# A change to a kernel

A Trainium2 kernel in raw Bass. Each change is traced through the code before it is run; then its result is given, and at the end why.

## The inputs

From the reference program:

~~~python
D_MODEL = 1024
BATCH = 1
SEQ = 2048
DEPTH = 1
HEAD_DIM = 64
MIX_WIDTH = D_MODEL
FOX_HEADS = (MIX_WIDTH // 2) // HEAD_DIM
SWA_Q_HEADS = (MIX_WIDTH // 2) // HEAD_DIM
SWA_KV_HEADS = 2
SWA_GROUP = SWA_Q_HEADS // SWA_KV_HEADS
WINDOW = 128
Q_BLOCK = 128
ROPE_THETA = 10000.0
RMS_EPS = 1e-6
FOX_W = FOX_HEADS * HEAD_DIM
SWA_W = SWA_Q_HEADS * HEAD_DIM
SWA_KV_W = SWA_KV_HEADS * HEAD_DIM
IN_SIZES = (FOX_W, FOX_W, FOX_W, FOX_HEADS, FOX_W, SWA_W, SWA_KV_W, SWA_KV_W, SWA_W)
IN_WIDTH = FOX_W * 4 + FOX_HEADS + SWA_W * 2 + SWA_KV_W * 2
N_META = 16
MIX_WIDTH_2 = D_MODEL
ATTN_WIDTH = MIX_WIDTH_2 // 2
HGRN_WIDTH = MIX_WIDTH_2 - ATTN_WIDTH
ATTN_HEADS = 8
ATTN_HEAD_DIM = ATTN_WIDTH // ATTN_HEADS
KV_RANK = 128
IDX_HEADS = 4
IDX_DIM = 64
TOPK_MAX = 256
HGRN_EXPAND = 128
HGRN_HEADS = HGRN_WIDTH // HGRN_EXPAND
HGRN_CHUNK = 64
REL_BUCKETS = 32
REL_MAX_DIST = 128
DN_ALPHA = (2 * DEPTH) ** 0.25
DN_BETA = (8 * DEPTH) ** -0.25
EPS = 1e-6
def setup_inputs(seed=0):
    out = dict(first_inputs(seed))
    for name, value in second_inputs(seed + 1).items():
        if name != "x":
            out[name + "_2"] = value
    return out
def setup_inputs(seed=0):
    import zlib
    import numpy as np
    out = dict(_drawn_inputs(seed))
    spreads = {}
    factors = {'sinks': 8.0,
     'meta_tokens_2': 6.66,
     'rel_bias_2': 8.0,
     'kv_norm_g_2': 8.0,
     'hgrn_norm_g_2': 2.851,
     'ln_b_2': 2.676}
    for name, (base, spread) in spreads.items():
        noise = np.random.default_rng([zlib.crc32(name.encode()), seed]).standard_normal(out[name].shape)
        drawn = base * np.exp(spread * noise) if base else spread * noise
        out[name] = __import__('jax').numpy.asarray(drawn.astype(out[name].dtype))
    for name, factor in factors.items():
        out[name] = (out[name] * factor).astype(out[name].dtype)
    return out
~~~

## The kernel

This version passes the check below. Parts that the changes do not touch are left out, as marked.

~~~python
import numpy as np
from contextlib import ExitStack
import concourse.bass as bass
from concourse import mybir
F32 = mybir.dt.float32
F32R = mybir.dt.float32r
BF16 = mybir.dt.bfloat16
I32 = mybir.dt.int32
ALU = mybir.AluOpType
ACT = mybir.ActivationFunctionType
AX = mybir.AxisListType
ds = bass.ds
P = 128
S = 2048
D = 1024
NT = S // P
DC = D // P
NMETA = 16
E = NMETA + S
NEG = -1.0e30
class Tally:
    def __init__(self, eng, sem):
        self.eng, self.sem, self.at, self.lap, self.base = eng, sem, 0, 0, 0
    def up(self, ins):
        ins.then_inc(self.sem, 1)
        self.at += 1
        return ins
# ... lines 28 to 34 left out
        self.at = self.base + self.per * laps
# ... lines 36 to 38 left out
    def sb(self, name, shape, dt=F32):
        return self.own.enter_context(self.nc.sbuf_tensor(name, shape, dt))
    def ps(self, name, shape, dt=F32):
        return self.own.enter_context(self.nc.psum_tensor(name, shape, dt))
    def sem(self, name):
        self.used.append(self.nc.alloc_semaphore(name=name))
        return self.used[-1]
# ... lines 46 to 225 left out
        self.before = before
# ... lines 227 to 236 left out
def stage_project(nc, used, tag, hT, w, jobs):
# ... lines 238 to 240 left out
    with ExitStack() as own:
# ... lines 242 to 280 left out
        def extent(job, q):
            wide = job.width * (2 if job.twice else 1)
            if q == job.full:
                at = slice(S, S + NMETA)
                return (wide, NMETA, at) if job.transposed else (NMETA, wide, at)
            if job.transposed:
                return wide, 512, slice(q * 512, (q + 1) * 512)
            return P, wide, slice(q * P, (q + 1) * P)
# ... lines 289 to 297 left out
        def _(gp):
            def split(job, n, pl):
# ... lines 300 to 303 left out
                gp.sem_inc(s_tick, 1)
# ... lines 305 to 369 left out
def make_masks(gp, own_, ident, mask_diag=None, mask_prev=None):
    own_.up(gp.memset(ident, 0.0))
    own_.settle()
    own_.up(gp.affine_select(out=ident, in_=ident, compare_op=ALU.not_equal, fill=1.0, base=0,
                             pattern=[[-1, P]], channel_multiplier=1))
    for mk, op_base in ((mask_diag, 0), (mask_prev, 1)):
        if mk is None:
            continue
        own_.up(gp.memset(mk, 0.0))
        own_.settle()
        if op_base == 0:
            own_.up(gp.affine_select(out=mk, in_=mk, compare_op=ALU.is_ge, fill=NEG, base=0,
                                     pattern=[[-1, P]], channel_multiplier=1))
        else:
            own_.up(gp.affine_select(out=mk, in_=mk, compare_op=ALU.is_gt, fill=NEG, base=0,
                                     pattern=[[1, P]], channel_multiplier=-1))
    own_.settle()
def stage_window(nc, used, FW, RW, positions, inv_freq, b_fgate, sinks, cum2, OB):
# ... lines 388 to 392 left out
    with ExitStack() as own:
# ... lines 394 to 413 left out
        T = m.sb("TW", [P, 2, 5, P])
# ... lines 415 to 439 left out
        s_T = m.sem("w_transposes_copied")
# ... lines 441 to 458 left out
        def _(sp):
# ... lines 460 to 462 left out
            sp.dma_start(freq[:], inv_freq.to_broadcast([P, 32])).then_inc(s_in, 16)
            sp.dma_start(bf[:], b_fgate.to_broadcast([P, H])).then_inc(s_in, 16)
            sp.dma_start(snk[:], sinks.to_broadcast([P, H])).then_inc(s_in, 16)
# ... lines 466 to 478 left out
        def _(gp):
# ... lines 480 to 482 left out
            for z in range(2):
                gp.tensor_copy(mask4[:, z], maskf[:])
                gp.tensor_copy(mask0[:, z, 1, :], maskf[:, 1, :])
                last = gp.memset(mask0[:, z, 0, :], NEG)
            own_.up(last)
            own_.up(gp.memset(T[:, 1, 4, :], 0.0))
# ... lines 489 to 491 left out
            def rope(n, par, first):
                if not isinstance(n, int):
                    gp.wait_ge(s_tr, n * 2 - 2)
                c_ = cos[:, ds(n, 1), :].to_broadcast([P, 10, 32])
                s_ = sin[:, ds(n, 1), :].to_broadcast([P, 10, 32])
# ... lines 497 to 499 left out
                for z, (a, b, op) in enumerate(((x1, x2, ALU.subtract), (x2, x1, ALU.add))):
                    gp.sem_inc(s_tick, 1)
# ... lines 502 to 523 left out
        def _(act):
# ... lines 525 to 531 left out
            act.activation(fe[:], fa[:], ACT.Exp, scale=-1.0).then_inc(s_act, 1)
            act.wait_ge(s_act, 1)
            act.activation(fl[:], fe[:], ACT.Ln, bias=1.0).then_inc(s_flog, 1)
# ... lines 535 to 538 left out
            def exps(n, g, par):
# ... lines 540 to 544 left out
                for j in range(4):
                    act.activation(pr[:, g, j], pS[:, g, j], ACT.Exp, bias=nm[:, g, j:j + 1], scale=0.125,
# ... lines 547 to 560 left out
        def _(v):
# ... lines 562 to 565 left out
            own_.up(v.tensor_tensor(ang[:], pos[:].unsqueeze(2).to_broadcast([P, NT, 32]),
                                    freq[:].unsqueeze(1).to_broadcast([P, NT, 32]), ALU.mult))
# ... lines 568 to 584 left out
            own_.up(v.tensor_tensor(f_row[:], f_row[:], bf[:].unsqueeze(1).to_broadcast([P, NT, H]), ALU.add))
# ... lines 586 to 602 left out
            def copy_T(n, par):
                v.wait_ge(s_tr, n * 2 + 1)
                v.tensor_copy(T[:, par, 0:4, :], pT[:]).then_inc(s_T, 1)
                v.wait_ge(s_tr, n * 2 + 2)
                v.tensor_copy(T[:, par, 4, :], pT[:, 0, :]).then_inc(s_T, 1)
# ... lines 608 to 620 left out
            def finish(n, g, par):
# ... lines 622 to 632 left out
                v.tensor_tensor(ob[:, par, g, :].rearrange("p (j d) -> p j d", d=HD),
                                pO[:, 0:4 * HD].rearrange("p (j d) -> p j d", d=HD),
                                rden[:, g, :].unsqueeze(2).to_broadcast([P, 4, HD]), ALU.mult).then_inc(s_ob, 1)
# ... lines 636 to 661 left out
        def _(pe):
# ... lines 663 to 671 left out
            def turn_over(n, par):
                pe.wait_ge(s_rot, n + 1)
                if not isinstance(n, int) or n >= 1:
                    pe.wait_ge(s_T, n * 2)
# ... lines 676 to 678 left out
                pe.wait_ge(s_T, n * 2 + 1)
                pe.transpose(pT[:, 0, :], rot[:, par, 4].rearrange("p b z c -> p (b z c)"), ident[:]).then_inc(s_tr, 1)
            def scores(n, g, par, first):
                s = n * 2 + g
                if g == 0:
                    pe.wait_ge(s_T, n * 2 + 2)
                if not isinstance(n, int) or n >= 1:
                    pe.wait_ge(s_ex, s - 1)
                half = slice(HD * g, HD * g + HD)
                for b in range(2):
                    pe.matmul(pS[:, g, 2 * b:2 * b + 2], lhsT=identb[:], rhs=(mask0 if first else mask4)[:],
                              start=True, stop=False, skip_group_check=True)
                for j in range(4):
                    for z, kp in ((0, 1 - par), (1, par)):
                        if first and z == 0:
                            continue
                        last = pe.matmul(pS[:, g, j, z, :], lhsT=T[half, par, j, :], rhs=T[half, kp, 4, :],
                                         start=False, stop=True, skip_group_check=True)
                last.then_inc(s_sc, 1)
# ... lines 698 to 719 left out
            scores(0, 0, 0, True)
            scores(0, 1, 0, True)
            values(0, 0, 0, True)
            turn_over(1, 1)
            scores(1, 0, 1, False)
            values(0, 1, 0, True)
            scores(1, 1, 1, False)
            values(1, 0, 1, False)
            with pe.Fori(1, NT // 2) as i:
                for par in range(2):
                    n = i * 2 + par
                    turn_over(n, par)
                    scores(n, 0, par, False)
                    values(n - 1, 1, 1 - par, False)
                    scores(n, 1, par, False)
# ... lines 735 to 737 left out
def stage_out(nc, used, tag, gated_T, part, gates, w_out, rows_in, rows_out, gate_row=None, ln=None, turned=False):
    HW = D // 2
    PASSES = ((0, 0), (0, 1), (1, 0))
    with ExitStack() as own:
# ... lines 742 to 788 left out
        def _(sp):
            if ln:
                for dst, src in ((gain, ln[0]), (offset, ln[1])):
                    sp.dma_start(dst[:], src.to_broadcast([P, D])).then_inc(s_c, 16)
# ... lines 793 to 855 left out
        def _(act):
# ... lines 857 to 871 left out
            def finish(n, b, r):
                if ln:
                    act.wait_ge(s_sum, n + 1)
                    act.activation(junk[:], tt[:, b, :], ACT.Square, bias=nmu[:, b:b + 1],
# ... lines 876 to 883 left out
        def _(v):
# ... lines 885 to 901 left out
            def finish(n, b, r):
                v.wait_ge(s_x[b], r * 16 + 16)
                one = slice(b, b + 1)
                v.wait_ge(s_st[b], r * 16)
                if ln:
                    v.wait_ge(s_y, n + 1)
                    own_.up(v.scalar_tensor_tensor(tt[:, b, :], xg[:, b, :], DN_ALPHA, pY[:, b, :], ALU.mult, ALU.add,
                                                   accum_out=mu[:, one]))
                    own_.settle()
                    own_.up(v.tensor_scalar(mu[:, one], mu[:, one], 1.0 / D, None, ALU.mult))
                    own_.settle()
                    v.tensor_scalar(nmu[:, one], mu[:, one], -1.0, None, ALU.mult).then_inc(s_sum, 1)
                v.wait_ge(s_ssq, n + 1)
                v.tensor_scalar(var[:, one], ssq[:, one], 1.0 / D, 1e-6, ALU.mult, ALU.add).then_inc(s_var, 1)
                v.wait_ge(s_std, n + 1)
                own_.up(v.reciprocal(rstd[:, one], std[:, one]))
                own_.settle()
                if ln:
                    own_.up(v.tensor_scalar(tt[:, b, :], tt[:, b, :], mu[:, one], rstd[:, one], ALU.subtract, ALU.mult))
# ... lines 921 to 924 left out
                else:
                    own_.up(v.scalar_tensor_tensor(tt[:, b, :], pY[:, b, :], rstd[:, one], gate_row[:],
# ... lines 927 to 932 left out
def stage_turn(nc, used, rows, meta, blocks, hT_meta, HT):
    NB = 4
    with ExitStack() as own:
# ... lines 936 to 995 left out
        def _(v):
# ... lines 997 to 999 left out
            for i in range(NT // NB):
                for j in range(NB):
                    at = slice(j * P, (j + 1) * P)
# ... lines 1003 to 1007 left out
def stage_recur(nc, used, QH, FH, FHm, IV, IVm, lb_raw, norm_g, RR):
# ... lines 1009 to 1011 left out
    with ExitStack() as own:
# ... lines 1013 to 1030 left out
        O, scale = m.sb("OG", [P, S]), m.sb("scaleG", [P, S])
# ... lines 1032 to 1058 left out
        def _(sp):
# ... lines 1060 to 1063 left out
            with sp.Fori(0, GH) as h:
                sp.wait_ge(s_qk, h)
                sp.sem_inc(s_tick[0], 1)
# ... lines 1067 to 1070 left out
                sp.sem_inc(s_tick[0], 1)
# ... lines 1072 to 1074 left out
        def _(gp):
# ... lines 1076 to 1088 left out
            for l, w in enumerate(LEVELS):
# ... lines 1090 to 1099 left out
                own_.up(gp.affine_select(out=view, in_=view, compare_op=ALU.is_gt, fill=0.0, base=w,
# ... lines 1101 to 1104 left out
            gp.sem_inc(s_const, 1)
# ... lines 1106 to 1132 left out
        def _(act):
            act.wait_ge(s_lb0, 1)
            act.activation(lexp[:], lp[:], ACT.Exp).then_inc(s_lb1, 1)
            with act.Fori(0, GH) as h:
# ... lines 1137 to 1150 left out
                for j in range(NI):
                    act.wait_ge(s_x, h * NI + j + 1)
                    at = slice(0, E) if j == 0 else slice(0, S)
# ... lines 1154 to 1168 left out
                act.activation(scale[:], pG[:].rearrange("p k c t -> p (k c t)"), ACT.Ln, bias=eps[:, 0:1], scale=1.0 / GD
                               ).then_inc(s_ln, 1)
                act.wait_ge(s_ln, h + 1)
                act.activation(scale[:], scale[:], ACT.Exp, scale=-0.5).then_inc(s_std, 1)
        @block.vector
        def _(v):
# ... lines 1175 to 1188 left out
            with v.Fori(0, GH) as h:
# ... lines 1190 to 1200 left out
                def difference(j):
                    v.wait_ge(s_z, h * NI + max(0, j - 2))
                    x = X[:, j % 3, :]
                    if j == 0:
                        c3 = lambda t: t[:, 0:S].rearrange("p (c k) -> p c k", k=P)
                        own_.up(v.tensor_tensor(c3(x), c3(b)[:, :, P - 1:P].to_broadcast([P, NT, P]), c3(b),
                                                ALU.subtract))
                        v.tensor_tensor(x[:, S:E], b[:, E - 1:E].to_broadcast([P, NMETA]), b[:, S:E], ALU.subtract
# ... lines 1209 to 1211 left out
                    else:
# ... lines 1213 to 1215 left out
                        ref = bb[:, :, 0, w - 1:w].to_broadcast([P, S // (2 * w), w])
                        own_.up(v.tensor_tensor(xb[:, :, 0, :], ref, bb[:, :, 0, :], ALU.subtract))
                        v.tensor_tensor(xb[:, :, 1, :], bb[:, :, 1, :], ref, ALU.subtract).then_inc(s_x, 1)
                def level(l):
                    for k in range(NG):
                        v.wait_ge(s_lv[k], h * (NL + 1) + l + 1)
                        v.sem_inc(s_tick[1], 1)
                        v.copy_predicated(AT[:, 4 * k:4 * k + 4, :],
                                          sel[:, l:l + 1, :].to_broadcast([P, 4, P]), pG[:, k]).then_inc(s_pc[k], 1)
# ... lines 1225 to 1249 left out
                v.sem_inc(s_tick[1], 1)
                v.scalar_tensor_tensor(O[:], O[:], gn[:, 0:1], scale[:], ALU.mult, ALU.mult).then_inc(s_res, 1)
                own_.leave(GH)
        @block.tensor
        def _(pe):
            pe.wait_ge(s_const, 1)
            with pe.Fori(0, GH) as h:
                def level(l, lhsT, rhs):
                    for k in range(NG):
                        pe.wait_ge(s_pc[k], h * (NL + 1) + l)
                        for c in range(4):
                            at = slice((4 * k + c) * P, (4 * k + c + 1) * P)
# ... lines 1262 to 1305 left out
TOPK = 256
# ... lines 1307 to 1310 left out
BAND = P + 96 + NMETA
# ... lines 1312 to 1329 left out
def stage_lift(nc, used, CK, CKm, kv_norm_g, w_uk, w_uv, rel_bias, tables, KT, VE, BVs):
    with ExitStack() as own:
# ... lines 1332 to 1334 left out
        scale = m.sb("scaleL", [P, 2, 512])
# ... lines 1336 to 1355 left out
        s_kst, s_vst, s_bst = ([m.sem(f"l_{n}_stored{b}") for b in range(2)] for n in ("keys", "values", "bias"))
        PIECES = [(at, min(512, E - at)) for at in range(0, E, 512)]
        KEYS = [(j, at, min(512, E - at)) for at in range(0, E, 512) for j in range(4)]
        def latent(t):
            return (NMETA, slice(0, NMETA)) if t == NT else (P, slice(NMETA + t * P, NMETA + (t + 1) * P))
# ... lines 1361 to 1387 left out
        def _(gp):
# ... lines 1389 to 1393 left out
            gp.sem_inc(s_const, 1)
        @block.vector
        def _(v):
# ... lines 1397 to 1402 left out
            for n, (at, wd) in enumerate(PIECES):
                v.wait_ge(s_std, n + 1)
                v.scalar_tensor_tensor(cT[:, at:at + wd], c[:, at:at + wd], g[:, 0:1], scale[:, n % 2, 0:wd],
# ... lines 1406 to 1418 left out
        def _(act):
# ... lines 1420 to 1423 left out
            for n, (at, wd) in enumerate(PIECES):
# ... lines 1425 to 1427 left out
                act.activation(scale[:, n % 2, 0:wd], pV[:, n % 2, 0:wd], ACT.Ln, bias=eps[:, 0:1], scale=1.0 / RANK
                               ).then_inc(s_ln, 1)
                act.wait_ge(s_ln, n + 1)
                act.activation(scale[:, n % 2, 0:wd], scale[:, n % 2, 0:wd], ACT.Exp, scale=-0.5).then_inc(s_std, 1)
# ... lines 1432 to 1508 left out
def stage_attend(nc, used, tag, QT, KT, VR, ZT, GT, cum2=None, rel=None):
# ... lines 1510 to 1514 left out
    with ExitStack() as own:
# ... lines 1516 to 1533 left out
        else:
# ... lines 1535 to 1540 left out
            bias = m.sb(n_("bias"), [P, 2, 3, BAND], F32R)
# ... lines 1542 to 1553 left out
        s_sc, s_ex, s_pv = m.sem(n_("scores")), m.sem(n_("probabilities")), m.sem(n_("values_summed"))
        s_ez, s_w, s_norm = m.sem(n_("gate_exponentials")), m.sem(n_("gate_weights")), m.sem(n_("output_gated"))
        s_st = [m.sem(n_(f"output_stored{b}")) for b in range(2)]
        if rel is not None:
            s_mk, s_bl, s_bias = m.sem(n_("masks_loaded")), [m.sem(n_(f"bias_loaded{b}")) for b in range(2)], m.sem(n_("bias_split"))
            s_mt = [m.sem(n_(f"mask_tile_loaded{k}")) for k in range(MR)]
        lower, upper = slice(0, HD), slice(HD, P)
# ... lines 1561 to 1580 left out
        def _(sp):
# ... lines 1582 to 1587 left out
            def load_side(h):
                b, cols_ = h % 2, slice(0, HD) if h % 2 == 0 else slice(HD, P)
# ... lines 1590 to 1616 left out
            if rel is not None:
                load_bias(0)
                for i in range(NT):
                    at = slice(OFF[i] + i * NMETA, OFF[i + 1] + (i + 1) * NMETA)
                    sp.dma_start(chosen[:, at], MK[:, at]).then_inc(s_mk, 16)
# ... lines 1622 to 1640 left out
        def _(gp):
            own_ = Tally(gp, s_gp)
            def step(ins):
                own_.up(ins)
                own_.settle()
# ... lines 1646 to 1659 left out
            if rel is None:
                step(gp.memset(maskf[:], 0.0))
                step(gp.affine_select(out=maskf[:, 0], in_=maskf[:, 0], compare_op=ALU.is_ge, fill=NEG, base=0,
                                      pattern=[[-1, P]], channel_multiplier=1))
                step(gp.affine_select(out=maskf[:, 1], in_=maskf[:, 1], compare_op=ALU.is_ge, fill=NEG, base=0,
# ... lines 1665 to 1668 left out
            gp.sem_inc(s_const, 1)
            def split_bias(h):
                b = h % 2
                gp.wait_ge(s_bl[b], 32 * (h // 2) + 32)
                gp.tensor_copy(bias[:, b, 0:2], biasf[:, b]).then_inc(s_bias, 1)
                gp.wait_ge(s_bias, 2 * h + 1)
                gp.tensor_tensor(bias[:, b, 2], biasf[:, b, 1], bias[:, b, 1].bitcast(F32), ALU.subtract).then_inc(s_bias, 1)
# ... lines 1676 to 1695 left out
        def _(pe):
            def max_scores(n):
# ... lines 1698 to 1713 left out
                if rel is not None and near(i, c, wd):
                    to, frm, k = near(i, c, wd)
                    last = pe.matmul(pM[:, n % 2, to:to + k], lhsT=ident_r[:], rhs=bias[:, b, 0, frm:frm + k],
# ... lines 1717 to 1725 left out
            def scores(u):
                h, j, kt = sw.units[u]
                b, B, k = h % 2, h * NJ + j, u % SR
                c0, nk = sw.first_col(j, kt), sw.keys(j, kt)
                if u == sw.unit0[B]:
                    pe.wait_ge(s_mr, B + 1)
                    if j == 0:
                        pe.wait_ge(s_split, 6 * h + 6)
                if u >= SR:
                    pe.wait_ge(s_ex, u - SR + 1)
                keys, queries = slice(kt * P, kt * P + nk), slice(j * QB4 + c0, (j + 1) * QB4)
                bank = pS[0:nk, k, c0:QB4]
                pe.matmul(bank, lhsT=KA[b][:, keys], rhs=QA[b][:, queries], start=True, stop=False)
                last = pe.matmul(bank, lhsT=KL[b][:, keys], rhs=QL[b][:, queries], start=False, stop=True)
                if rel is None and kt >= 4 * j:
                    last = pe.matmul(pS[:, k, c0:c0 + P], lhsT=identb[:], rhs=mask[:, 1], start=False, stop=True,
                                     skip_group_check=True)
                if rel is not None:
                    if near_turned(j, kt):
                        to, frm, wd = near_turned(j, kt)
                        for z in (1, 2):
                            pe.matmul(pS[0:nk, k, to:to + wd], lhsT=ident_r[:, 0:nk], rhs=bias[:, b, z, frm:frm + wd],
                                      start=False, stop=True, skip_group_check=True)
                    pe.wait_ge(s_mt[u % MR], 16 * (u // MR) + 16)
                    last = pe.matmul(bank, lhsT=identb[0:nk, 0:nk],
                                     rhs=mkt[0:nk, u % MR, c0 - mask_tile_col(j, kt):QB4 - mask_tile_col(j, kt)],
                                     start=False, stop=True, skip_group_check=True)
                last.then_inc(s_sc, 1)
# ... lines 1754 to 1766 left out
            for u in steps():
# ... lines 1768 to 1771 left out
                if 0 <= u < U:
                    scores(u)
# ... lines 1774 to 1776 left out
        def _(act):
# ... lines 1778 to 1782 left out
            def exps(u):
# ... lines 1784 to 1788 left out
                act.activation(PT[0:nk, u % PR, c0:QB4], pS[0:nk, u % SR, c0:QB4], ACT.Exp, scale=0.125
# ... lines 1790 to 1795 left out
            def gate(B):
# ... lines 1797 to 1800 left out
                act.activation(ez[den, B % 2], zz[den, B % 2], ACT.Exp, scale=-1.0).then_inc(s_ez, 1)
# ... lines 1802 to 1815 left out
        def _(v):
            own_ = Tally(v, s_dve)
            def take_max(n):
# ... lines 1819 to 1824 left out
                else:
# ... lines 1826 to 1828 left out
                    v.tensor_tensor_reduce(junk[:, n % 2, 0:wd], pM[:, n % 2, 0:wd], chosen[:, at:at + wd], 1.0, 3.0 * NEG,
# ... lines 1830 to 1849 left out
            def invert(B, z):
                out = halves(B // NJ)[0]
                at = slice(z * 2 * P, (z + 1) * 2 * P)
# ... lines 1853 to 1866 left out
            if rel is not None:
                v.wait_ge(s_mk, 16 * NT)
# ... lines 1869 to 1883 left out
def stage_choose(nc, used, blocks, hT_meta, HT, w, strips, QI, KW, MK, MKT):
    CH = 512
    FREE = TOPK // P
    NQ = NT - FREE
    BASE = OFF[FREE]
# ... lines 1889 to 1895 left out
                for q in ([2 * z, 2 * z + 1] + ([4] if z == 0 and s.meta is not None else []))]
    NP_ = len(products)
    ends_tile = {n: max(p for p, (m_, q) in enumerate(products) if m_ == n) for n in range(len(tiles))}
    ends_half = [max(p for p, (n, q) in enumerate(products) if n < len(strips) and q == b) for b in range(2)]
    units = [(i, c, pair) for i in range(FREE, NT) for c in range(-(-(i + 1) * P // CH)) for pair in range(2)]
    NU = len(units)
    unit_end = {i: max(u for u, (k, c, pair) in enumerate(units) if k == i) for i in range(FREE, NT)}
    def units_after(p):
        return range(min(NU, PER * p), min(NU, PER * (p + 1)))
    SCORED = -(-NU // PER)
    def taken_by(r):
        return min(NP_, SCORED + (21 * (r + 1)) // 10)
    GROUPS = [(i, kt) for i in range(NT) for kt in range(0, i + 2, 4)]
    def groups_of(i):
        return [n for n, (k, kt) in enumerate(GROUPS) if k == i]
    def group(i, kt):
        return range(kt, min(kt + 4, i + 2))
    def keys_of(i, kt):
        return NMETA if kt == i + 1 and i % 4 == 3 else P
    def turned_after(p):
        back = NP_ - 1 - p
        return [15 - back // 2 - 1] if back % 2 == 0 and 0 <= 14 - back // 2 else []
    with ExitStack() as own:
        m = Memory(nc, own, used)
        w_raw = m.sb("cw_raw", [P, 2, DC, P])
        w_part = [[m.sb(f"cw_{n}{b}", [P, DC, P], F32R) for b in range(2)] for n in ("hi", "lo")]
        stage = m.sb("cstage", [P, RING, CH])
        ident, causal = m.sb("identI", [P, P]), m.sb("causalI", [P, P])
        identb = m.sb("identbI", [P, P], BF16)
        wq = m.sb("wI", [P, NT, IH])
        wh = m.sb("whI", [P, NT, IH])
        x = m.sb("xI", [P, OFF[NT] - BASE])
        key, bit, cand, low, mask = (m.sb(n + "I", [P, NQ], I32) for n in ("key", "bit", "cand", "low", "msk"))
        ones = m.sb("onesbI", [P, NQ], I32)
        T, bias, count, want, quota = (m.sb(n + "I", [P, NQ]) for n in ("T", "bias", "count", "want", "quota"))
        mk_free = m.sb("mkfreeI", [P, FREE, NMETA + (FREE + 1) * P], BF16)
        k_parts = m.sb("kpartsI", [P, S], F32R)
        q_high, q_low = (m.sb(n, [P, 2, IH, P], F32R) for n in ("qhighI", "qlowI"))
        shared = m.sb("sharedI", [P, 6144])
        rl = shared[:, 0:4096].rearrange("p (s h k) -> p s h k", s=4, h=2)
# ... lines 1936 to 1942 stand in the diff
        s_raw = [m.sem(f"c_weights_loaded{b}") for b in range(2)]
        s_hi, s_split = m.sem("c_weights_high"), m.sem("c_weights_split")
        s_prod, s_evac = m.sem("c_product_done"), m.sem("c_product_staged")
        s_out = [m.sem(f"c_product_stored{k}") for k in range(RING)]
        s_blk = [[m.sem(f"c_block{b}_chunk{c}_loaded") for c in range(DC)] for b in range(2)]
        s_in, s_const, s_gp, s_dve, s_act = (m.sem("i_" + n) for n in (
            "weights_loaded", "constants", "pool_own", "dve_own", "act_own"))
        s_kin, s_ksplit, s_qsplit = m.sem("i_keys_loaded"), m.sem("i_keys_split"), m.sem("i_queries_split")
        s_qin = [m.sem(f"i_queries_loaded{b}") for b in range(2)]
        s_wt, s_wc = m.sem("i_weights_turned"), m.sem("i_weights_copied")
# ... lines 1953 to 1958 stand in the diff
            return x[:, OFF[i] - BASE:OFF[i + 1] - BASE]
        def mk(i):
            if i < FREE:
                return mk_free[:, i]
            return scores(i).bitcast(BF16)
        def extent(n, q):
            return (NMETA, slice(S, S + NMETA)) if q == 4 else (CH, slice(q * CH, (q + 1) * CH))
        def stores_through(n):
            return sum(len(group(*g)) for g in GROUPS[n % 4:n + 1:4])
        block = own.enter_context(nc.Block())
        @block.sync
        def _(sp):
            sp.dma_start(w_T, KW[ID:ID + IH, :]).then_inc(s_in, 16)
            for half in range(2):
                sp.dma_start(k_raw[half * ID:(half + 1) * ID, :], KW[0:ID, :]).then_inc(s_kin, 16)
            def load_weights(n):
                if n >= 2:
                    sp.wait_ge(s_split, n - 1)
                first = tiles[n][1].first
                sp.dma_start(w_raw[:, n % 2], wv[:, :, first:first + P]).then_inc(s_raw[n % 2], 16)
            def store_product(p):
                n, q = products[p]
                z, strip = tiles[n]
                wd, at = extent(n, q)
                sp.wait_ge(s_evac, p + 1)
                dest = strip.meta if q == 4 else strip.dest[:, at]
                sp.dma_start(dest, stage[:, p % RING, 0:wd]).then_inc(s_out[p % RING], 16)
            def load_block(b):
                sp.wait_ge(s_prod, ends_half[b] + 1)
                for c in range(DC):
                    for part in range(2):
                        sp.dma_start(blocks[part][b][:, c, :].bitcast(F32), HT[part, b, :, c, :]).then_inc(s_blk[b][c], 16)
            def store_mask(i):
                n, at = NMETA + (i + 1) * P, OFF[i] + i * NMETA
                sp.wait_ge(s_mk, i + 1)
                sp.dma_start(MK[:, at:at + n], mk(i)[:, 0:n]).then_inc(s_st, 16)
            load_weights(0)
            load_weights(1)
            for p, (n, q) in enumerate(products):
                if p in ends_half:
# ... lines 1999 to 2002 left out
                for i in turned_after(p):
# ... lines 2004 to 2009 left out
        def _(gp):
            own_ = Tally(gp, s_gp)
            make_masks(gp, own_, ident[:], causal[:])
            for ins in (gp.tensor_copy(identb[:], ident[:]), gp.memset(mk_free[:], 0.0)):
                own_.up(ins)
            own_.settle()
            for i in range(FREE):
                n = NMETA + (i + 1) * P
                own_.up(gp.tensor_copy(mk_free[:, i, n - P:n], causal[:]))
                own_.up(gp.memset(mk_free[:, i, n:n + P - NMETA], NEG))
            own_.settle()
            gp.sem_inc(s_const, 1)
            lower, upper = slice(0, ID), slice(ID, P)
            def split_weights(n):
                b = n % 2
                gp.wait_ge(s_raw[b], 16 * (n // 2) + 16)
                if n >= 2:
                    gp.wait_ge(s_prod, ends_tile[n - 2] + 1)
                gp.tensor_copy(w_part[0][b][:], w_raw[:, b]).then_inc(s_hi, 1)
                gp.wait_ge(s_hi, n + 1)
                gp.tensor_tensor(w_part[1][b][:], w_raw[:, b], w_part[0][b][:].bitcast(F32), ALU.subtract
                                 ).then_inc(s_split, 1)
                gp.wait_ge(s_split, n + 1)
            def split_queries(i):
                b, n = i % 2, i - FREE
                gp.wait_ge(s_qin[b], 32 * (n // 2) + 32)
                if n >= 2:
                    gp.wait_ge(s_sc, unit_end[i - 2] + 1)
                gp.tensor_copy(q_high[:, b], q_raw[:, b]).then_inc(s_qsplit, 1)
                gp.wait_ge(s_qsplit, 2 * n + 1)
                gp.tensor_tensor(q_low[lower, b], q_raw[lower, b], q_high[lower, b].bitcast(F32), ALU.subtract
                                 ).then_inc(s_qsplit, 1)
                gp.wait_ge(s_qsplit, 2 * n + 2)
            split_weights(0)
            gp.wait_ge(s_kin, 32)
            gp.tensor_copy(k_parts[:], k_raw).then_inc(s_ksplit, 1)
            gp.wait_ge(s_ksplit, 1)
            gp.tensor_tensor(k_parts[upper], k_raw[upper], k_parts[upper].bitcast(F32), ALU.subtract
                             ).then_inc(s_ksplit, 1)
            gp.wait_ge(s_ksplit, 2)
# ... lines 2050 to 2062 stand in the diff
                n, q = products[p]
                z, b = tiles[n][0], n % 2
                wd, at = extent(n, q)
                pe.wait_ge(s_split, n + 1)
                if p >= RING:
                    pe.wait_ge(s_evac, p - RING + 1)
                for c in range(DC):
                    if n == len(strips) and q < 4:
                        pe.wait_ge(s_blk[q % 2][c], 32)
                    for a, (ph, pw) in enumerate(PASSES):
                        rhs = hT_meta[ph][:, c, :] if q == 4 else blocks[ph][q % 2][:, c, :]
                        last = pe.matmul(bank[:, p % RING, 0:wd], lhsT=w_part[pw][b][:, c, :], rhs=rhs,
                                         start=(c == 0 and a == 0), stop=(c == DC - 1 and a == 2))
                last.then_inc(s_prod, 1)
            def score(u):
                i, c, pair = units[u]
                wd = min(CH, (i + 1) * P - c * CH)
                pe.wait_ge(s_qsplit, 2 * (i - FREE) + 2)
                if u >= 2:
                    pe.wait_ge(s_rl, u - 1)
                keys = slice(c * CH, c * CH + wd)
                for z in range(2):
                    h = 2 * pair + z
                    pe.matmul(pS[:, u % 2, z, 0:wd], lhsT=q_high[:, i % 2, h, :], rhs=k_parts[:, keys],
                              start=True, stop=False)
                    last = pe.matmul(pS[:, u % 2, z, 0:wd], lhsT=q_low[0:ID, i % 2, h, :], rhs=k_parts[0:ID, keys],
                                     start=False, stop=True)
                last.then_inc(s_sc, 1)
            def turn_mask(n):
                i, kt0 = GROUPS[n]
                pe.wait_ge(s_mk, i + 1)
                if n >= 4:
                    pe.wait_ge(s_mc, n - 3)
                for kt in group(i, kt0):
                    rows = keys_of(i, kt)
                    last = pe.matmul(pS[0:rows, n % 4 // 2, n % 2, (kt - kt0) * P:(kt - kt0 + 1) * P],
                                     lhsT=mk(i)[:, kt * P:kt * P + rows], rhs=identb[:], start=True, stop=True)
                last.then_inc(s_mt, 1)
            pe.wait_ge(s_const, 1)
            pe.wait_ge(s_in, 16)
# ... lines 2103 to 2107 left out
            for p in range(NP_):
# ... lines 2109 to 2111 left out
                for i in turned_after(p):
# ... lines 2113 to 2118 left out
        def _(act):
            own_ = Tally(act, s_act)
            def load_queries(i):
                b, n = i % 2, i - FREE
                if n >= 2:
                    act.wait_ge(s_qsplit, 2 * (n - 2) + 2)
                for half in range(2):
                    act.dma_start(q_raw[half * ID:(half + 1) * ID, b],
                                  QI.rearrange("(h d) t -> d h t", d=ID)[:, :, i * P:(i + 1) * P]).then_inc(s_qin[b], 16)
            def take_product(p):
                n, q = products[p]
                wd, at = extent(n, q)
                act.wait_ge(s_prod, p + 1)
                if p >= RING:
                    act.wait_ge(s_out[p % RING], 16 * (p // RING))
                act.activation(stage[:, p % RING, 0:wd], bank[:, p % RING, 0:wd], ACT.Copy).then_inc(s_evac, 1)
            def relu(u):
                i, c, pair = units[u]
                wd = min(CH, (i + 1) * P - c * CH)
                act.wait_ge(s_sc, u + 1)
                if u >= 4:
                    act.wait_ge(s_add, (u - 4) // 2 + 1)
                act.activation(rl[:, u % 4, :, 0:wd], pS[:, u % 2, :, 0:wd], ACT.Relu, scale=0.125).then_inc(s_rl, 1)
                if c == 0 and pair == 0 and i + 2 < NT:
                    load_queries(i + 2)
            def mask_out(n):
                i, kt0 = GROUPS[n]
                j, r = divmod(i, 4)
                act.wait_ge(s_mt, n + 1)
                if n >= 4:
                    act.wait_ge(s_ms[n % 4], 16 * stores_through(n - 4))
                kts = list(group(i, kt0))
                full = [kt for kt in kts if keys_of(i, kt) == P]
                source = pS[:, n % 4 // 2, n % 2]
                if full:
                    last = act.activation(turned[:, n % 4, 0:len(full)],
                                          source[:, 0:len(full) * P].rearrange("p (a b) -> p a b", b=P), ACT.Copy)
                if len(full) < len(kts):
                    last = act.activation(turned[0:NMETA, n % 4, len(full)],
                                          source[0:NMETA, len(full) * P:(len(full) + 1) * P], ACT.Copy)
                last.then_inc(s_mc, 1)
                act.wait_ge(s_mc, n + 1)
                for z, kt in enumerate(kts):
# ... lines 2162 to 2167 stand in the diff
            act.wait_ge(s_wc, 1)
            for p in range(SCORED):
                take_product(p)
                for u in units_after(p):
                    relu(u)
            done = SCORED
            for r in range(BITS):
                act.wait_ge(s_cand, r + 1)
                for i in BY_ACT:
                    j = i - FREE
                    if own_.at >= 2:
                        act.wait_ge(s_act, own_.at - 1)
                    own_.up(act.activation(junk_a[:, own_.at % 2, 0:(i + 1) * P], scores(i), ACT.Sign,
                                           bias=bias[:, j:j + 1], accum_out=count[:, j:j + 1]))
                own_.settle()
                act.sem_inc(s_counted, 1)
                while done < taken_by(r):
                    take_product(done)
                    done += 1
            assert not any(turned_after(p) for p in range(done))
# ... lines 2188 to 2195 stand in the diff
                act.wait_ge(s_ms[n % 4], 16 * stores_through(n))
        @block.vector
        def _(v):
            own_ = Tally(v, s_dve)
            def step(ins):
                own_.up(ins)
                own_.settle()
# ... lines 2203 to 2208 stand in the diff
            for i in range(FREE, NT):
                last = v.memset(want[:, i - FREE:i - FREE + 1], float(2 * TOPK - (i + 1) * P if i in BY_ACT else TOPK))
            own_.up(last)
            step(v.tensor_scalar(wh[:], wq[:], 0.5, None, ALU.mult))
            v.wait_ge(s_const, 1)
            v.sem_inc(s_mk, FREE)
            for u in range(0, NU, 2):
                i, c, pair = units[u]
                n = (i + 1) * P
                to = scores(i)
                wd = min(CH, n - c * CH)
                at = slice(c * CH, c * CH + wd)
                v.wait_ge(s_rl, u + 1)
                step(v.tensor_scalar(to[:, at], rl[:, u % 4, 0, 0:wd], wh[:, i, 0:1], None, ALU.mult))
                step(v.scalar_tensor_tensor(to[:, at], rl[:, u % 4, 1, 0:wd], wh[:, i, 1:2], to[:, at], ALU.mult, ALU.add))
                v.wait_ge(s_rl, u + 2)
                step(v.scalar_tensor_tensor(to[:, at], rl[:, (u + 1) % 4, 0, 0:wd], wh[:, i, 2:3], to[:, at],
                                            ALU.mult, ALU.add))
                v.scalar_tensor_tensor(to[:, at], rl[:, (u + 1) % 4, 1, 0:wd], wh[:, i, 3:4], to[:, at],
                                       ALU.mult, ALU.add).then_inc(s_add, 1)
                v.wait_ge(s_add, u // 2 + 1)
                if at.stop == n:
                    step(v.tensor_tensor(to[:, i * P:n], to[:, i * P:n], causal[:], ALU.add))
            def as_float(key_, to):
                step(v.tensor_scalar(low[:], key_, 31, 1, ALU.arith_shift_right, ALU.logical_shift_right))
                step(v.tensor_tensor(low[:], key_, low[:], ALU.bitwise_xor))
                step(v.tensor_tensor(to, low[:], ones[:], ALU.bitwise_xor))
            def tally_of(i, compare):
                j = i - FREE
                v.wait_ge(s_dve, own_.at - 1)
                own_.up(v.tensor_scalar(junk_v[:, own_.at % 2, 0:(i + 1) * P], scores(i), T[:, j:j + 1], None, compare,
                                        ALU.add, accum_out=count[:, j:j + 1]))
            for r in range(BITS):
                step(v.tensor_tensor(cand[:], key[:], bit[:], ALU.bitwise_or))
                as_float(cand[:], T[:].bitcast(I32))
                v.tensor_scalar(bias[:], T[:], -1.0, None, ALU.mult).then_inc(s_cand, 1)
                for i in range(FREE, NT):
                    if i not in BY_ACT:
                        tally_of(i, ALU.is_ge)
                v.wait_ge(s_counted, r + 1)
                own_.settle()
                step(v.tensor_tensor(mask[:], count[:], want[:], ALU.is_ge))
                step(v.tensor_scalar(mask[:], mask[:], 31, 31, ALU.logical_shift_left, ALU.arith_shift_right))
                step(v.tensor_tensor(mask[:], mask[:], bit[:], ALU.bitwise_and))
                step(v.tensor_tensor(key[:], key[:], mask[:], ALU.bitwise_or))
                step(v.tensor_scalar(bit[:], bit[:], 1, None, ALU.logical_shift_right))
            def count_above():
                for i in range(FREE, NT):
                    tally_of(i, ALU.is_gt)
                own_.settle()
            as_float(key[:], T[:].bitcast(I32))
            count_above()
            step(v.tensor_scalar(mask[:], count[:], float(TOPK), None, ALU.is_ge))
            step(v.tensor_scalar(low[:], key[:], 16, 16, ALU.logical_shift_left, ALU.logical_shift_right))
            step(v.tensor_tensor(low[:], low[:], mask[:], ALU.add))
            step(v.tensor_scalar(cand[:], key[:], 16, None, ALU.logical_shift_right))
            step(v.tensor_scalar(mask[:], low[:], 16, None, ALU.logical_shift_right))
            step(v.tensor_tensor(cand[:], cand[:], mask[:], ALU.add))
            step(v.tensor_scalar(cand[:], cand[:], 16, None, ALU.logical_shift_left))
# ... lines 2268 to 2288 stand in the diff
                  inv_freq, buckets, buckets_turned, out):
    def scratch(name, shape, dt=F32):
        return nc.dram_tensor("scratch_" + name, shape, dt, kind="Internal").ap()
    HALF = SCRATCH_ROW
    X1 = scratch("x1", (S, D))
    used = []
    QK, ZAT = scratch("qk", (2 * HALF, S)), scratch("za", (HALF, S))
    VF, RW, ZBR = scratch("vf", (S, HALF + H)), scratch("rw", (S, 768)), scratch("zb", (S, HALF))
    cum2 = scratch("cum", (2 * H, S))
    GA, OB = scratch("ga", (HALF, S)), scratch("ob", (S, HALF))
    with ExitStack() as first:
        gate_row = first.enter_context(nc.sbuf_tensor("gate_row", [P, D], F32))
        with ExitStack() as rows:
            hT = [rows.enter_context(nc.sbuf_tensor(n, [P, DC, S], F32R)) for n in ("hT_high", "hT_low")]
            stage_modulate(nc, used, x[0], c, w_ada, b_ada, g_pre, g_post, hT, gate_row)
            stage_project(nc, used, "p1_", lambda part, c, at: hT[part][:, c, at], w_in,
                          [Job(VA, (HALF + H) // 2, 2, False, VF), Job(QB, 384, 2, False, RW), Job(ZB, 256, 2, False, ZBR),
                           Job(ZA, P, HALF // P, True, ZAT), Job(0, P, 2 * HALF // P, True, QK)])
        stage_window(nc, used, VF[:, HALF:HALF + H], RW, positions, inv_freq, b_fgate, sinks, cum2, OB)
        stage_attend(nc, used, "f_", QK[0:HALF], QK[HALF:], VF, ZAT, GA, cum2=cum2)
        stage_out(nc, used, "o1_", GA, OB, ZBR, w_out, x[0], X1,
                  gate_row=gate_row)
    clear(nc, used)
    Q_A, C_KV, Q_IDX, K_IDX, W_IDX, Q_H, F_H, I_H, GATE_H = 0, 512, 640, 896, 960, 1476, 1988, 2500, 3012
    GATE_A = W_IDX + IH
    QAT, QI, KW = scratch("qa", (HALF, S)), scratch("qi", (IH * ID, S)), scratch("ki", (ID + IH, S))
    CK, CKm = scratch("ckv", (RANK, S)), scratch("ckv_meta", (RANK, NMETA))
    GAT, GHT = scratch("gate_a", (HALF, S)), scratch("gate_h", (HALF, S))
    QH = scratch("qh", (HALF, S))
    FH, FHm = scratch("fh", (HALF, S)), scratch("fh_meta", (HALF, NMETA))
    IV, IVm = scratch("ih", (HALF, S)), scratch("ih_meta", (HALF, NMETA))
    RRT, GA2 = scratch("rr", (HALF, S)), scratch("ga2", (HALF, S))
    MK, MKT = scratch("mask", (P, OFF[NT] + NT * NMETA), BF16), scratch("mask_turned", (P, MASK_COLS), BF16)
    KT, VE = scratch("keys", (HALF, E)), scratch("values", (E, HALF))
    BV, BVT = scratch("bias", (H, P, PITCH)), scratch("bias_turned", (H, P, PITCH))
    HT = scratch("turned_blocks", (2, 2, P, DC, 512))
    def strips_of(first, dest, meta=None):
        return [Strip(first + r, dest[r:r + P], None if meta is None else meta[r:r + P])
                for r in range(0, dest.shape[0], P)]
    strips = (strips_of(C_KV, CK, CKm) + strips_of(F_H, FH, FHm) + strips_of(I_H, IV, IVm) + strips_of(Q_H, QH)
# ... lines 2329 to 2370 left out
~~~

## The check

Each version is built for the chip and then run in the instruction-level simulator with its race detector on. The run must end, and the outputs must be finite and agree with the reference within bounds. A version can fail by a data race, a semaphore race, a deadlock, NaN or inf, wrong values, a read of memory that it has not written, or a refusal by the build. The simulator fills memory that was never written with NaN and refuses most reads of bytes that still belong to an earlier tile.

## Change 1, to the kernel above

~~~diff
--- before.py
+++ after.py
@@ -1936,7 +1936,9 @@
         k_raw, w_T = shared[:, 0:S], shared[0:IH, S:2 * S]
         q_raw = shared[:, 4096:5120].rearrange("p (b h t) -> p b h t", b=2, h=IH)
         junk_v, junk_a = (shared[:, a:a + 2048].bitcast(BF16).rearrange("p (s k) -> p s k", s=2) for a in (0, 2048))
-        eq, rank, one_row = shared[:, 0:2048], shared[:, 2048:4096], shared[:, 4096:5120].bitcast(BF16)
+        eq = shared[:, 0:3072].bitcast(BF16).rearrange("p (s k) -> p s k", s=3)
+        rank = shared[:, 3072:5120]
+        one, floor = m.sb("oneI", [P, 1]), m.sb("floorI", [P, 1])
         turned = shared[:, 5120:6144].bitcast(BF16).rearrange("p (s a k) -> p s a k", s=4, a=4)
         bank = m.ps("cbank", [P, RING, CH])
         pS = m.ps("pSI", [P, 2, 2, CH])
@@ -1953,6 +1955,7 @@
         s_sc, s_rl, s_add = m.sem("i_scores"), m.sem("i_relu"), m.sem("i_added")
         s_cand, s_counted = m.sem("i_candidates"), m.sem("i_signs_summed")
         s_mk, s_st = m.sem("i_mask"), m.sem("i_mask_stored")
+        s_T, s_eq, s_keep = m.sem("i_thresholds_final"), m.sem("i_equal_keys"), m.sem("i_keys_kept")
         s_mt, s_mc = m.sem("i_mask_turned"), m.sem("i_mask_copied")
         s_ms = [m.sem(f"i_mask_turned_stored{k}") for k in range(4)]
         def scores(i):
@@ -2050,13 +2053,25 @@
             for i in (FREE, FREE + 1):
                 split_queries(i)
             split_weights(1)
-            ready = FREE + 2
+            def find_equal(i):
+                j = i - FREE
+                gp.wait_ge(s_T, 1)
+                if j >= 3:
+                    gp.wait_ge(s_mk, i - 2)
+                gp.tensor_scalar(eq[:, j % 3, 0:(i + 1) * P], scores(i), T[:, j:j + 1], None, ALU.is_equal).then_inc(s_eq, 1)
+                gp.wait_ge(s_eq, j + 1)
+            ready, found = FREE + 2, FREE
             for n in range(2, len(tiles)):
+                while any(found in turned_after(p) for p in range(ends_tile[n - 1] + 1)):
+                    find_equal(found)
+                    found += 1
                 while ready < NT and unit_end[ready - 2] < PER * ends_tile[n - 2]:
                     split_queries(ready)
                     ready += 1
                 split_weights(n)
             assert ready == NT
+            for i in range(found, NT):
+                find_equal(i)
         @block.tensor
         def _(pe):
             def product(p):
@@ -2162,6 +2177,13 @@
                     at = MASK_AT[j, kt] + r * P - mask_tile_col(j, kt)
                     rows = keys_of(i, kt)
                     act.dma_start(MKT[0:rows, at:at + P], turned[0:rows, n % 4, z]).then_inc(s_ms[n % 4], 16)
+            def fill_mask(i):
+                if i < FREE:
+                    return
+                n, j = (i + 1) * P, i - FREE
+                act.wait_ge(s_keep, j + 1)
+                act.activation(mk(i)[:, NMETA:NMETA + n], eq[:, j % 3, 0:n], ACT.Identity, bias=floor[:, 0:1], scale=-NEG
+                               ).then_inc(s_mk, 1)
             for i in (FREE, FREE + 1):
                 load_queries(i)
             act.wait_ge(s_ksplit, 2)
@@ -2188,8 +2210,10 @@
             for p in range(done, NP_):
                 take_product(p)
                 for i in turned_after(p):
+                    fill_mask(i)
                     for n in groups_of(i):
                         mask_out(n)
+            fill_mask(NT - 1)
             for n in groups_of(NT - 1):
                 mask_out(n)
             for n in range(len(GROUPS) - 4, len(GROUPS)):
@@ -2203,6 +2227,8 @@
             v.wait_ge(s_wt, 1)
             v.tensor_copy(wq[:].rearrange("p t h -> p (t h)"), pS[:, 1, 1, 0:NT * IH]).then_inc(s_wc, 1)
             v.wait_ge(s_wc, 1)
+            own_.up(v.memset(one[:], 1.0))
+            own_.up(v.memset(floor[:], NEG))
             own_.up(v.memset(key[:], 0))
             own_.up(v.memset(ones[:], -1))
             own_.up(v.memset(bit[:], -2**31))
@@ -2268,21 +2294,19 @@
             step(v.tensor_scalar(low[:], low[:], 16, 16, ALU.logical_shift_left, ALU.logical_shift_right))
             step(v.tensor_tensor(key[:], cand[:], low[:], ALU.bitwise_or))
             as_float(key[:], T[:].bitcast(I32))
+            v.sem_inc(s_T, 1)
             count_above()
-            own_.up(v.memset(one_row, 1.0))
             step(v.tensor_scalar(quota[:], count[:], -1.0, float(TOPK), ALU.mult, ALU.add))
             for i in range(FREE, NT):
                 n, j = (i + 1) * P, i - FREE
-                one = slice(j, j + 1)
-                e = eq[:, 0:n]
-                v.wait_ge(s_mk, i)
-                step(v.tensor_scalar(e, scores(i), T[:, one], None, ALU.is_equal))
-                step(v.tensor_tensor_scan(rank[:, 0:n], one_row[:, 0:n], e, 0.0, ALU.mult, ALU.add))
-                step(v.scalar_tensor_tensor(e, rank[:, 0:n], quota[:, one], e, ALU.is_le, ALU.mult))
-                step(v.scalar_tensor_tensor(e, scores(i), T[:, one], e, ALU.is_gt, ALU.add))
+                at = slice(j, j + 1)
+                e = eq[:, j % 3, 0:n]
+                v.wait_ge(s_eq, j + 1)
+                step(v.tensor_tensor_scan(rank[:, 0:n], one[:].to_broadcast([P, n]), e, 0.0, ALU.mult, ALU.add))
+                step(v.scalar_tensor_tensor(e, rank[:, 0:n], quota[:, at], e, ALU.is_le, ALU.mult))
+                step(v.scalar_tensor_tensor(e, scores(i), T[:, at], e, ALU.is_gt, ALU.add))
                 own_.up(v.memset(mk(i)[:, 0:NMETA], 0.0))
-                own_.up(v.memset(mk(i)[:, NMETA + n:P + n], NEG))
-                v.tensor_scalar(mk(i)[:, NMETA:NMETA + n], e, -1.0, -NEG, ALU.add, ALU.mult).then_inc(s_mk, 1)
+                v.memset(mk(i)[:, NMETA + n:P + n], NEG).then_inc(s_keep, 1)
 SCRATCH_ROW = H * HD
 def build_program(nc, x, c, positions, w_ada, b_ada, g_pre, w_in, b_fgate, sinks, w_out, g_post, meta_tokens,
                   rel_bias, lb_raw, w_in_2, kv_norm_g, w_uk, w_uv, hgrn_norm_g, w_out_2, ln_g, ln_b,
~~~

### Trace

1. The diff in order.
 - Views: `eq` becomes three BF16 slots over `shared[:, 0:3072]`, `rank` moves to fp32 columns 3072:5120, `one_row` goes, and `one` and `floor` ([P, 1]) are new.
 - Semaphores `s_T`, `s_eq`, `s_keep` are added.
 - Pool: `find_equal(i)` writes `eq[:, j % 3]` and is called among the weight splits and after them.
 - ScalarE: `fill_mask(i)` reads `eq`, writes `mk(i)` and increments `s_mk`, before each `mask_out` group.
 - VectorE: memsets of `one` and `floor`; `v.sem_inc(s_T, 1)` before the second `count_above()`; the loop waits on `s_eq`, and its last memset increments `s_keep` in place of `s_mk`.

2. Column map of `shared`, in fp32 columns. Each `eq` slot holds 2048 BF16 values, which is 1024 columns: slot 0 is 0:1024, slot 1 is 1024:2048, slot 2 is 2048:3072. `rank` is 3072:5120 and `turned` is 5120:6144, so those two are disjoint. The line `junk_v, junk_a = (shared[:, a:a + 2048].bitcast(BF16)...s=2) for a in (0, 2048)` puts `junk_v` slots at 0:1024 and 1024:2048, and `junk_a` slots at 2048:3072 and 3072:4096. So `eq` slots 0 and 1 are exactly the two `junk_v` slots. `rank` overlaps `junk_a` slot 1 and all of `q_raw` (4096:5120).

3. Can `rank` or `eq` slot 2 meet `junk_a` or `q_raw`? The last Sign pass is closed by `own_.settle()` then `act.sem_inc(s_counted, 1)`, and VectorE waits `s_counted` for r = BITS - 1 before it computes the final T. `q_raw` is read by `split_queries`, whose results feed every score that T depends on. Both older uses precede `s_T`, so these overlaps close.

4. Can `eq` slots 0 and 1 meet `junk_v`? VectorE does `as_float(key[:], T[:].bitcast(I32))`, which settles, then `v.sem_inc(s_T, 1)`, then `count_above()`. That function calls `tally_of(i, ALU.is_gt)` for i = 2 to 15. Each call issues `v.tensor_scalar(junk_v[:, own_.at % 2, 0:(i + 1) * P], ...)`. So after `s_T` reaches 1, VectorE makes fourteen writes, alternating between the two `junk_v` slots.

5. The Pool side, first trip: i = 2, j = 0. The wait is `gp.wait_ge(s_T, 1)`; `if j >= 3` is false. It then writes `eq[:, 0, 0:384]`, fp32 columns 0:192. Second trip: i = 3, j = 1, 512 BF16 values at columns 1024:1280, after only `s_T` and its own `s_eq`. Neither waits on anything that VectorE signals after `count_above()`. The tallies increment only `s_dve`, which Pool never waits on in the printed lines. Whichever parity `own_.at` has, fourteen alternating tallies cover both slots, each from column 0 of the slot, at least 384 values wide. The bytes therefore overlap.

6. Does some other chain order Pool behind the tallies? The waits ahead of these two calls on Pool are `s_raw`, `s_prod`, `s_hi`, `s_split`, `s_qin`, `s_sc` and `s_qsplit`. They follow loads, products, scores and Pool's own splits. Products depend on evacuations, which ScalarE performs without waiting on VectorE's second count. The first ScalarE wait that lies behind that count is `act.wait_ge(s_keep, j + 1)` for i = 2. `s_keep` for j = 0 comes after VectorE's `v.wait_ge(s_eq, 1)`, so it is itself downstream of `find_equal(2)`. It cannot order that call. No edge exists: VectorE's scratch write and Pool's `eq` write are unordered. If Pool writes first, a tally also replaces the equality flags with greater-than flags.

7. Later trips: i = 4, j = 2 uses columns 2048:3072, outside `junk_v`. For i = 5, j = 3, `gp.wait_ge(s_mk, 3)` is met by `fill_mask(2)`, which follows `s_keep` 1 and so the whole second count. At i = 15, j = 13, slot 1, the wait is `s_mk >= 13`, from `fill_mask(12)`, j = 10, also slot 1. Slot reuse is sound; the conflict lies in j = 0 and j = 1.

8. Could Pool lock everything up before that? T needs BITS rounds, and ScalarE evacuates up to `taken_by(r)` products in them. The printed assert says no turned product lies below `done`. `find_equal(2)` goes ahead of `split_weights(n)` only when the product with `back` = 24, p = NP_ - 25, is at or below `ends_tile[n - 1]`. That product is past `done`, and the weights up to tile n - 1 are already split. For i = 5 the awaited `fill_mask(2)` follows `take_product(NP_ - 25)`, which needs no weights beyond tile n - 1 either. Part of the product ordering is left out; the printed lines show no cycle.

9. `s_mk` counting: `v.sem_inc(s_mk, FREE)` gives 2, then `fill_mask(2)` gives 3, and `fill_mask(15)` gives 16. `store_mask(i)` and `turn_mask` wait for i + 1, which matches. `fill_mask` for i = 0 and 1 returns at once. `s_keep` rises to 14 and is awaited as j + 1. ScalarE's writes to `mk(i)` follow VectorE's settled reads of `scores(i)` and Pool's read, through `s_eq` then `s_keep`.

10. Operands. Pool's operands are all SBUF, as its lack of PSUM access requires. `T` is a per-partition fp32 scalar. Flags 0 and 1 are exact in BF16; ranks stay in fp32. The activation gives 1e30·1 - 1e30 = 0 for kept and -1e30 for dropped, equal to the old formula. `floor` and `one` are memset by VectorE before scoring, long before `s_keep`; the step settling those memsets precedes the loop. Removing `one_row` leaves no reader, since the scan takes `one[:].to_broadcast([P, n])`. The added space is small.

11. Ranking. The missing order between `find_equal(2)`/`find_equal(3)` and the second `count_above()` exists on every schedule as a matter of waits. Whether values also go wrong depends on timing and would come later. The forecast is a data race on `shared`, columns 0:2048, between Pool's write of `eq` and VectorE's writes of `junk_v`.

Verdict before the run: it fails with a data race (chance of passing: 4 in 100).

### Result

The version failed with a data race.

~~~text
RaceCondition: Single-core race (core 0)
WRITE(sharedI) without proper synchronization with prior op WRITE(sharedI) which is DVE instruction #2143, but this WRITE is only synchronized with DVE instructions through #2142.
Prior Instruction I-21070 : DVE TensorScalarPtr wait:S[i_dve_own]>=707 out=[dt.bfloat16@sharedI_set:[[12288, 128], [1, 384]], dt.float32@countI_set:[[14, 128], [1, 1]]] in=[dt.float32@xI_set:[[17024, 128], [1, 384]], dt.float32@TI_set:[[14, 128], [1, 1]]] op0=AluOpType.is_gt reverse0=False op1=AluOpType.add reverse1=False apply_transpose=False is_tensor_scalar_addr=False is_scalar_tensor_tensor=False is_tensor_tensor_scan=False negate_second_output=False  update:S[i_dve_own]++1
Current Instruction I-14267 :  PL TensorScalarPtr wait:S[i_thresholds_final]>=1 out=[dt.bfloat16@sharedI_set:[[12288, 128], [1, 384]]] in=[dt.float32@xI_set:[[17024, 128], [1, 384]], dt.float32@TI_set:[[14, 128], [1, 1]]] op0=AluOpType.is_equal reverse0=False op1=AluOpType.bypass reverse1=False apply_transpose=False is_tensor_scalar_addr=False is_scalar_tensor_tensor=False is_tensor_tensor_scan=False negate_second_output=False  update:S[i_equal_keys]++1
~~~

## Trying a fix

Steps 4 to 6 found it. DVE #2143 is `tally_of(2, ALU.is_gt)` writing 384 BF16 values of `junk_v`; PL I-14267 is `find_equal(2)` writing the same 384. `i_thresholds_final` >= 1 reaches only DVE #2142, so the signal must follow the tallies, which also covers `find_equal(3)`.

~~~diff
--- before.py
+++ after.py
@@ -2295,6 +2295,6 @@
             step(v.tensor_tensor(key[:], cand[:], low[:], ALU.bitwise_or))
             as_float(key[:], T[:].bitcast(I32))
+            count_above()
             v.sem_inc(s_T, 1)
-            count_above()
             step(v.tensor_scalar(quota[:], count[:], -1.0, float(TOPK), ALU.mult, ALU.add))
             for i in range(FREE, NT):
~~~

`count_above()` ends in `own_.settle()`, so `s_T` now follows all fourteen tallies and both `junk_v` slots are free before Pool writes `eq`. The second count waits for nothing from Pool or `s_eq`, so no cycle is added, and no space or semaphore count changes. What remains is a fault hidden behind the first: left-out product ordering, or the mask values from the ScalarE activation. The printed waits and the 1e30 arithmetic make either unlikely. Chance of passing: 88 in 100.

The patched version passed the check.

The run confirms the moved `sem_inc` in the simulator; the patched version was not run on a chip. The body of `settle` is left out; that it waits for the tallies is taken from its use, and the pass bears it out. The patch cures the fault and gives up the overlap of Pool's first equality passes with the second count. "the signal must follow the tallies" is too strong: a second semaphore raised after `count_above()` and awaited by `find_equal(2)`, with `s_T` left in place, would order the same writes.

## Why change 1 failed

A signal orders only the work ahead of it: `s_T` vouched for the thresholds, not for the scratch that the second count still wrote. The Trainium skill's overview says that engines run in parallel, synchronize only through semaphores, and that unsynced access to the same memory is a real hazard. Before the change VectorE wrote `eq` itself, after `count_above()` had settled. A chip could be harmed: a late tally could replace equality flags with greater-than flags (not run).

The trace in hindsight. Steps 2 and 4 to 6 decided it: the slot map, the position of the `sem_inc`, and the lack of any other path from the tallies to `find_equal(2)`. The message confirms slot 0; `find_equal(3)` against slot 1 follows from the same lines but is not named there. Step 6's list of Pool's waits leaves out `s_gp`, `s_kin` and `s_ksplit`, which carry Pool's own work and the key loads and so follow no tally of the second count.

Step 8 rested partly on left-out product ordering, and said so. The patched version's pass, with the bodies of `find_equal` and `fill_mask` unchanged, settles in the simulator the doubts about deadlock, the `s_mk` count, operands and values. Step 3's overlaps with `junk_a` and `q_raw` raised no report there either, and no second fault showed.

To carry over. When one engine's output reuses scratch that another engine also uses, check that some chain of waits ahead of the write follows the completion of every earlier use of those bytes, not merely the readiness of the inputs.
